# A change to a kernel

A Trainium2 kernel in raw Bass. Each change is traced through the code before it is run; then its result is given, and at the end why.

## The inputs

From the reference program:

~~~python
D_MODEL = 1024
BATCH = 1
SEQ = 1024
DEPTH = 2
DEC_BATCH = 1
DEC_SEQ = 64
PAST_LEN = 2048
CHUNK = 64
N_EVEN = (DEPTH + 1) // 2
N_ODD = DEPTH // 2
PLE_DIM = 256
D_A = D_MODEL // 2
CONV_W = 3
H_F = 8
HD_F = 64
D_F = H_F * HD_F
D_MIX = D_A + D_F
IN_COLS = 3 * D_A + 3 * D_F + H_F
IN_SPLITS = (D_A, 2 * D_A, 3 * D_A, 3 * D_A + D_F, 3 * D_A + 2 * D_F, 3 * D_A + 3 * D_F)
QBLK = 128
HD_R = 64
H_R = D_MODEL // HD_R
LORA_W = 64
LORA_A = 64
LORA_G = 128
D_FF = -(-8 * D_MODEL // (3 * 256)) * 256
NORM_EPS = 1e-6
GN_EPS = 64e-5
L2_EPS = 1e-12
NEG_INF = -1e30
RWKV_NAMES = ('r_mu', 'r_w_r', 'r_w_k', 'r_w_v', 'r_w_o', 'r_w0', 'r_w1', 'r_w2', 'r_a0', 'r_a1', 'r_a2',
              'r_g1', 'r_g2', 'r_k_k', 'r_k_a', 'r_r_k', 'r_ln_w', 'r_ln_b')
kernel_name = 'hybrid_conv_fox_rwkv7_stream_step'
~~~

The reference program's inputs, by name, type and shape:

~~~text
x_prompt: float32 [1, 1024, 1024]
x_sample: float32 [1, 64, 1024]
p_prompt: float32 [2, 1, 1024, 256]
p_sample: float32 [2, 1, 64, 256]
cache_k: float32 [1, 1, 2048, 8, 64]
cache_v: float32 [1, 1, 2048, 8, 64]
cache_logf: float32 [1, 1, 2048, 8]
state_conv: float32 [1, 1, 2, 512]
state_shift: float32 [1, 1, 1024]
state_wkv: float32 [1, 1, 16, 64, 64]
mix_norm_pre: float32 [2, 1024]
mix_norm_post: float32 [2, 1024]
ffn_norm_pre: float32 [2, 1024]
ffn_norm_post: float32 [2, 1024]
e_w_in: float32 [1, 1024, 3080]
e_b_f: float32 [1, 8]
e_conv_w: float32 [1, 3, 512]
e_w_out: float32 [1, 1024, 1024]
r_mu: float32 [1, 6, 1024]
r_w_r: float32 [1, 1024, 1024]
r_w_k: float32 [1, 1024, 1024]
r_w_v: float32 [1, 1024, 1024]
r_w_o: float32 [1, 1024, 1024]
r_w0: float32 [1, 1024]
r_w1: float32 [1, 1024, 64]
r_w2: float32 [1, 64, 1024]
r_a0: float32 [1, 1024]
r_a1: float32 [1, 1024, 64]
r_a2: float32 [1, 64, 1024]
r_g1: float32 [1, 1024, 128]
r_g2: float32 [1, 128, 1024]
r_k_k: float32 [1, 1024]
r_k_a: float32 [1, 1024]
r_r_k: float32 [1, 16, 64]
r_ln_w: float32 [1, 1024]
r_ln_b: float32 [1, 1024]
f_w_gate: float32 [2, 1024, 2816]
f_w_up: float32 [2, 1024, 2816]
f_w_down: float32 [2, 2816, 1024]
ple_norm: float32 [2, 1024]
ple_gate: float32 [2, 1024, 1024]
ple_proj: float32 [2, 256, 1024]
~~~

## The kernel

This version passes the check below. Parts that the changes do not touch are left out, as marked.

~~~python
from contextlib import ExitStack, contextmanager
import numpy as np
import concourse.bass as bass
from concourse import mybir
F32 = mybir.dt.float32
F32R = mybir.dt.float32r
BF16 = mybir.dt.bfloat16
U8 = mybir.dt.uint8
ALU = mybir.AluOpType
ACT = mybir.ActivationFunctionType
AX_X = mybir.AxisListType.X
P = 128
# ... lines 13 to 24 left out
HF = 8
# ... lines 26 to 31 left out
NPAIR = HR // 2
C = 64
# ... lines 34 to 49 left out
V = {n: i for i, n in enumerate(VEC)}
NV = len(VEC)
CST = {"ident": (0, P), "ones": (P, P), "pair": (2 * P, P), "causal": (3 * P, P), "causal2": (4 * P, C),
       "gram_even": (4 * P + C, P), "gram_odd": (5 * P + C, P), "ident2": (6 * P + C, C)}
NCST = 6 * P + 2 * C
LEVELS = (1, 2, 4, 8, 16, 32)
NL = len(LEVELS) - 1
class Tally:
    def __init__(self, engine):
        self.engine, self.n, self.per, self.i = engine, {}, {}, None
    def val(self, name, off=0):
        base = self.n.get(name, 0) + off
        if self.per.get(name):
            return self.i * self.per[name] + base
        return base
    def some(self, name, off=0):
        return bool(self.per.get(name)) or self.n.get(name, 0) + off > 0
    def up(self, name, k=1):
        self.n[name] = self.n.get(name, 0) + k
        return self.val(name)
    @contextmanager
    def loop(self, times, **per):
        before = dict(self.n)
        with self.engine.Fori(0, times) as i:
            self.i, self.per = i, per
            yield i
        for name in self.n.keys() | per.keys():
            moved = self.n.get(name, 0) - before.get(name, 0)
            assert moved == per.get(name, 0), (self.engine, name, moved, per.get(name, 0))
            self.n[name] = self.n.get(name, 0) + moved * (times - 1)
        self.i, self.per = None, {}
# ... lines 81 to 93 left out
def build_trunk(nc, I, O, stop=99):
    ctx = ExitStack()
    with ctx:
        def sb(name, shape, dt=F32):
            return ctx.enter_context(nc.sbuf_tensor(name, shape, dt))
        def sem(name):
            return ctx.enter_context(nc.semaphore(name))
# ... lines 101 to 125 left out
        ps = ctx.enter_context(nc.psum_tensor("ps", [P, 8, 512], F32))
# ... lines 127 to 155 left out
        Lb = [{n: B[:, 4 * u + j, :] for j, n in enumerate("rkwa")} for u in range(2)]
# ... lines 157 to 161 left out
        def part(cols):
            nonlocal o_
            o_ += NPAIR * cols
            return Bf[:, o_ - NPAIR * cols:o_].rearrange("p (a n) -> p a n", a=NPAIR)
        ZB, ZV = [part(3 * C) for _ in range(2)], [part(3 * C) for _ in range(2)]
        ZA = [part(3 * C) for _ in range(4)]
        Gs, AB, Ms = [part(2 * P) for _ in range(2)], [part(C) for _ in range(2)], [part(C) for _ in range(2)]
        BK, UV, BKUV = [], [], []
        for _ in range(2):
            BK.append(part(P))
            UV.append(part(P))
# ... lines 173 to 175 left out
        ST, MT, Y = (Tf[:, NPAIR * C * j:NPAIR * C * (j + 1)].rearrange("p (a n) -> p a n", a=NPAIR)
                     for j in range(3))
        MT_BANK, PU_BANK, OUT_BANK, PREP_BANK = 2, 3, 5, 6
        def four_of(bank, half):
            return ps[:, bank, 256 * half:256 * half + 256].rearrange("p (a n) -> p a n", a=4)
        eLC = sb("eLC", [P, NPAIR, NCHUNK + 1])
        def k(name):
            o, n = CST[name]
            return cst[:, o:o + n]
# ... lines 185 to 188 left out
        def pset(s):
            return ps[:, NCH * s:NCH * s + NCH, 0:CH]
# ... lines 191 to 199 left out
        names = ["setup", "held", "x_in", "mm_done", "read0", "read1", "w_used", "wl_ready", "xh_ready", "xl_ready", "h_out", "h_in", "sq_ready", "sq_used", "rs_ready",
# ... lines 201 to 206 left out
                 "zi0", "zi1", "z_dup", "g_done", "g_ready", "m_init", "tok_done", "tok_read", "n_done", "n_ready", "mt_done", "mt_ready", "a_done", "a_ready", "u_done", "u_ready", "st_done", "oo_done", "oo_read", "st_read", "m_ready", "m0_ready", "y_done", "y_ready",
                 "z_done", "t_done", "m_first", "c_done", "c_ready", "c_u", "c_st", "c_in", "chunk_done", "st_ready", "state_in", "state_out", "pa_done", "pb_done",
                 "y_out0", "y_out1", "y_in", "y_used", "mid_ready", "mid_hi", "mid_split", "o_all", "l_in", "l_out", "dve_p", "act_p", "pool_p", "gn_ready"]
        S = {n: sem(n) for n in names}
# ... lines 211 to 214 left out
        def _(sp):
# ... lines 216 to 234 left out
            with t.loop(2, chunk=4) as i:
                for j in range(4):
                    chunk(I["wout"][bass.ds(i * 4 + j, 1)].rearrange("a p n -> (a p) n"), KT * P)
            def channel_mixer(l):
                for half in range(2):
                    with t.loop(HALF // 2, chunk=4) as i:
# ... lines 241 to 244 left out
                    with t.loop(KT // 2, chunk=4) as i:
# ... lines 246 to 252 left out
                with t.loop(KT // 2, chunk=4) as i:
# ... lines 254 to 265 left out
            with t.loop(3 * KT // 4, chunk=4) as i:
                for j in range(4):
                    chunk(I["wrkv"][bass.ds(i * 4 + j, 1)].rearrange("a p n -> (a p) n"), KT * P)
            with t.loop(2, chunk=4) as i:
# ... lines 270 to 273 left out
        def _(pe):
# ... lines 275 to 277 left out
            def unit(chunks, xs, cols=P, rows=P, ws=None):
# ... lines 279 to 281 left out
                for count in chunks:
# ... lines 283 to 287 left out
                    for j in range(count):
                        for c in range(NCH):
                            ins = nc.tensor.matmul(
                                ps[0:cols, NCH * s + c, 0:CH], W[0:rows, slot, j * cols:(j + 1) * cols],
# ... lines 292 to 296 left out
            def split_unit(xh, xl, cols=P, arriving=False, chunks=(KT,), mids=False):
# ... lines 298 to 300 left out
                for count in chunks:
# ... lines 302 to 305 left out
                    for j in range(count):
# ... lines 307 to 311 left out
                        for n, (w, x) in enumerate(((wh, xh), (wh, xl), (wl, xh))):
                            for c in range(NCH):
                                ins = nc.tensor.matmul(ps[0:cols, NCH * s + c, 0:CH], w[:, j * cols:(j + 1) * cols],
# ... lines 315 to 320 left out
            def sums(lhs, x):
# ... lines 322 to 324 left out
                for c in range(NCH):
                    ins = nc.tensor.matmul(ps[:, NCH * s + c, 0:CH], lhs, x[:, c * CH:(c + 1) * CH],
# ... lines 327 to 331 left out
            def norm_direct():
# ... lines 333 to 336 left out
                for j in range(KT):
                    pe.wait_ge(S["sq_ready"], base + j + 1)
                    for c in range(NCH):
                        ins = nc.tensor.matmul(ps[:, NCH * s + c, 0:CH], k("ones"), TM[:, j % 2, c * CH:(c + 1) * CH],
# ... lines 341 to 343 left out
                pe.sem_inc(S["sq_used"], 1)
# ... lines 345 to 347 left out
            def split_units(count, xh, xl):
                for j in range(4):
                    split_unit(xh, xl, arriving=(j == 0))
                with t.loop(count // 4 - 1, chunk=4, w_used=4, wl_ready=4, wh=4, mm_done=4, read0=2, read1=2,
# ... lines 352 to 354 left out
            def dense8(count):
                with t.loop(count // 4, chunk=4, w_used=4, mm_done=4, read0=2, read1=2, w0=16, w1=16, w2=16, w3=16):
# ... lines 357 to 363 left out
            for tt in range(9):
# ... lines 365 to 368 left out
                for j in range(KT):
                    if tt == 0:
                        pe.wait_ge(S["xl_ready"], t.up("xl_ready"))
                    for m, (x, w) in enumerate(((xh, wvh3), (xh, wvl3), (xl, wvh3))):
                        ins = nc.tensor.matmul(ps[0:n, NCH * s, :], x[j][:, c0:c0 + n], w[:, j, :],
# ... lines 374 to 376 left out
            with t.loop(2, chunk=4, w_used=4, wl_ready=4, wh=4, mm_done=4, read0=2, read1=2, w0=16, w1=16, w2=16, w3=16):
                for j in range(4):
                    split_unit(xh, xl)
            split_unit(xh, xl, cols=HF)
            for j in range(3 * NA):
                split_unit(xh, xl)
            def s_set(u):
                return ps[:, 2 * (u % 2):2 * (u % 2) + 2, :]
            PTp = [ps[:, 4 + b, :] for b in range(2)]
            def scores(u, b):
                qb, h = u // 2, u % 2
                r = slice(C * h, C * h + C)
# ... lines 389 to 398 left out
                nc.tensor.matmul(st[:, (nk - P) // 512, o:o + P], identb[:, :], causb[:, 0:P],
                                 start=False, stop=True, skip_group_check=True).then_inc(S["s_done"], 1)
                t.up("s_done")
            def turn_exp(u):
                pe.wait_ge(S["e_ready"], t.up("e_ready"))
                for blk in range(u // 2 + 1):
                    ins = nc.tensor.transpose(PTp[blk // 4][:, P * (blk % 4):P * (blk % 4) + P],
                                              EXP[u % 2][:, P * blk:P * blk + P], k("ident"))
                ins.then_inc(S["pt_done"], 1)
                t.up("pt_done")
            def values(u, b):
# ... lines 410 to 415 left out
                for blk in range(qb + 1):
                    ins = nc.tensor.matmul(ps[:, 6 + h, 0:C], PT[u % 2][:, P * blk:P * blk + P],
# ... lines 418 to 420 left out
            def turn():
                pe.wait_ge(S["o_read"], t.val("o_done"))
                nc.tensor.transpose(ps[:, 7, 0:P], OT, k("ident")).then_inc(S["ot_done"], 1)
# ... lines 424 to 426 left out
            with t.loop(2, s_done=32, e_ready=32, pt_done=32, o_done=32, ot_done=16, staged=2):
# ... lines 428 to 440 left out
            with t.loop(2, s_done=6, e_ready=2, pt_done=6, o_done=2, ot_done=2, staged=2, kv_in0=64, kv_in1=64):
                for b in range(2):
# ... lines 443 to 446 left out
                    for piece in range(3):
                        pe.wait_ge(S["s_read"], t.val("s_done", -1))
                        st = ps[:, 2 * (piece % 2):2 * (piece % 2) + 2, :]
# ... lines 450 to 459 left out
                    for part in range(3):
                        pe.wait_ge(S["pt_read"], t.val("pt_done"))
                        pe.sem_inc(S["held"], 1)
                        for blk in range(8 * part, min(17, 8 * part + 8)):
                            n = P if blk < 16 else C
                            ins = nc.tensor.transpose(PTp[blk % 8 // 4][0:n, P * (blk % 4):P * (blk % 4) + P],
                                                      Es[:, P * blk:P * blk + n], k("ident"))
# ... lines 467 to 470 left out
                    for h in range(2):
                        r = slice(C * h, C * h + C)
                        for blk in range(17):
                            n = P if blk < 16 else C
                            vb = Vc[:, blk, r] if blk < 16 else Vn[0:C, r]
                            ins = nc.tensor.matmul(ps[r, 6, 0:C], PTL[0:n, P * blk + C * h:P * blk + C * h + C], vb,
                                                   start=(blk == 0), stop=(blk == 16), skip_group_check=True)
# ... lines 478 to 481 left out
                    pe.sem_inc(S["held"], 1)
                    nc.tensor.transpose(ps[0:C, 7, 0:P], OTs, k("ident")).then_inc(S["ot_done"], 1)
# ... lines 484 to 489 left out
            def channel_mixer():
# ... lines 491 to 496 left out
                for half in range(2):
# ... lines 498 to 500 left out
                    with t.loop(HALF // 2, chunk=4, w_used=4, wl_ready=4, wh=4, mm_done=4, read0=2, read1=2,
# ... lines 502 to 508 left out
                    with t.loop(KT // 2 - 1, chunk=4, w_used=4, wl_ready=4, wh=4, mm_done=2, read0=1, read1=1,
# ... lines 510 to 523 left out
                with t.loop(KT // 2 - 1, chunk=4, w_used=4, wl_ready=2, wh=2, mm_done=4, read0=2, read1=2,
# ... lines 525 to 534 left out
            def lora(b, first, rows, out):
                pe.wait_ge(S["xn_ready"], t.up("xn_ready", KT))
                unit([KT], X[b], cols=rows)
# ... lines 538 to 544 left out
                for m in range(KT):
                    s, mm, rd = t.unit()
                    pe.wait_ge(S[f"read{s}"], t.val(f"read{s}", -1))
                    for c in range(NCH):
                        ins = nc.tensor.matmul(ps[:, NCH * s + c, 0:CH], W[0:rows, slot, m * P:(m + 1) * P],
                                               out[0:rows, c * CH:(c + 1) * CH], start=True, stop=True)
                        if m == 0 and c == 0:
                            first_use(ins)
                    ins.then_inc(S["mm_done"], 1)
            lora(0, 0, C, B[:, 16, :])
            lora(1, 0, C, B[:, 17, :])
            lora(0, 0, P, B[:, 16, :])
            for n in range(2):
                pe.wait_ge(S["xn_ready"], t.up("xn_ready", KT))
                xs = X[(n + 1) % 2]
                dense8(KT)
            pe.wait_ge(S["xn_ready"], t.up("xn_ready", KT))
            xs = X[1]
            with t.loop(2, mm_done=12, read0=6, read1=6, key_sq=4, rk_ready=4, chunk=4, w_used=4, w0=16, w1=16, w2=16, w3=16):
                for u in range(4):
                    pe.wait_ge(S["key_sq"], t.up("key_sq"))
                    sums(k("pair"), TM[:, 1, :])
                    unit([KT], xs)
                    pe.wait_ge(S["rk_ready"], t.up("rk_ready"))
# ... lines 569 to 574 stand in the diff
                pe.wait_ge(S[name], t.up(name, n))
                pe.sem_inc(S["held"], 1)
            def full_clock(n):
                for _ in range(n):
                    nc.tensor.matmul(ps[:, 0, :], k("ident"), cst[:, 0:4 * P], start=True, stop=True)
            def gram(c, g):
                if g == 0:
                    await_("z_dup")
                    pe.wait_ge(S["tok_read"], t.val("tok_read"))
                else:
                    pe.wait_ge(S["g_ready"], t.val("g_done"))
                pe.sem_inc(S["held"], 1)
                for p, a, h, r in heads(g):
                    ins = nc.tensor.matmul(ps[:, PREP_BANK + h, P * a:P * a + P],
                                           ZB[c % 2][r, p, C * h:C * h + P], ZA[c % 4][r, p, C * h:C * h + P],
                                           start=True, stop=True)
                ins.then_inc(S["g_done"], 1)
                t.up("g_done")
            def turn_n(c, g):
                await_("g_ready")
                pe.wait_ge(S["n_ready"], t.val("n_done"))
                pe.wait_ge(S["oo_read"], t.val("oo_read", 1))
                pe.sem_inc(S["held"], 1)
                t.up("n_done")
                for p, a, h, r in heads(g):
                    o = P * h + C - C * h
                    ins = nc.tensor.matmul(ps[r, OUT_BANK, 256 * g + C * a:256 * g + C * a + C],
                                           Gs[c % 2][r, p, o:o + C], k("ident")[r, r], start=True, stop=True)
                ins.then_inc(S["n_done"], 1)
            def token_major(c, g):
                pe.wait_ge(S["tok_read"], t.val("tok_read"))
                pe.wait_ge(S["g_ready"], t.val("g_done"))
                pe.sem_inc(S["held"], 1)
                for p, a, h, r in heads(g):
                    for j, z in enumerate((ZB[c % 2], ZV[c % 2])):
                        o = P * a + C * j
                        ins = nc.tensor.transpose(ps[:, PREP_BANK + h, o:o + C], z[r, p, C * h:C * h + P],
# ... lines 612 to 625 stand in the diff
                        await_("m_ready")
                for p, a, h, r in heads(g):
                    ins = nc.tensor.matmul(ps[r, g, C * a:C * a + C], AB[c % 2][r, p, :], Ms[c % 2][r, p, :],
# ... lines 629 to 636 stand in the diff
                                           start=True, stop=True)
                ins.then_inc(S["z_done"], 1)
            def pu(g, a, r):
                return ps[r, PU_BANK + g, C * a:C * a + C]
            def from_state(c, g):
# ... lines 642 to 653 stand in the diff
                for p, a, h, r in heads(g):
                    ins = nc.tensor.matmul(pu(g, a, r), Ms[c % 2][r, p, :], P1[r, p, :], start=True, stop=True,
                                           skip_group_check=True)
                ins.then_inc(S["u_done"], 1)
            def outputs(c, g):
                await_("u_ready")
# ... lines 660 to 672 stand in the diff
                    ins = nc.tensor.matmul(pu(g, a, r), BK[c % 2][:, p, r], UV[c % 2][:, p, r],
                                           start=True, stop=True, skip_group_check=True)
# ... lines 675 to 711 stand in the diff
                z(4, 1)
                if prepare:
                    turn_n(c + 2, 0)
            pe.wait_ge(S["st_ready"], 1)
            pe.wait_ge(S["z_dup"], t.val("z_dup", 1))
            full_clock(5)
            gram(0, 0)
            gram(0, 1)
            turn_n(0, 0)
            turn_n(0, 1)
# ... lines 722 to 729 stand in the diff
                if l == 3:
                    gram(1, 1)
                z(l, 1)
            turn_n(1, 0)
            with t.loop(3, z_dup=4, g_done=8, g_ready=8, tok_read=16, n_done=8, m_first=8, m_ready=8 * NL, n_ready=8, mt_ready=8 * NL,
                        y_ready=8 * NL, c_in=8, a_ready=8, u_ready=8, oo_read=8):
                for c in range(4):
                    chunk(c)
            for c in range(12, NCHUNK):
                chunk(c, prepare=c + 2 <= NCHUNK)
            for g in range(2):
                await_("m_ready")
            full_clock(11)
            pe.wait_ge(S["state_in"], 16)
            for g in range(2):
                from_state(NCHUNK, g)
            for g in range(2):
                solve(NCHUNK, g)
            for g in range(2):
                outputs(NCHUNK, g)
                to_state(NCHUNK, g)
            for g in range(2):
                await_("c_in")
# ... lines 753 to 765 left out
        def _(act):
# ... lines 767 to 780 left out
            def copy_unit(dst, cols=P, func=ACT.Copy, **kw):
                s, mm, rd = t.unit()
                act.wait_ge(S["mm_done"], mm)
                nc.scalar.activation(c3(dst)[0:cols], pset(s)[0:cols], func, **kw).then_inc(S[f"read{s}"], 1)
                return s, rd
            def upper(src, dst):
                for j in range(KT):
                    act.wait_ge(S["normed"], t.up("normed"))
                    nc.scalar.activation(dst[j], src[j], ACT.Copy).then_inc(S["xh_ready"], 1)
            def upper_of_block():
                for j in range(KT):
                    nc.scalar.activation(Br[:, j, :], B[:, 8 + j, :], ACT.Copy).then_inc(S["xh_ready"], 1)
# ... lines 793 to 802 left out
            for tt in range(9):
# ... lines 804 to 806 left out
                nc.scalar.activation(Vt[0:n, tt, :], ps[0:n, NCH * s, :], ACT.Copy).then_inc(S[f"read{s}"], 1)
            with t.loop(2, mm_done=4, read0=2, read1=2) as i:
# ... lines 809 to 811 left out
            for c in range(NA):
# ... lines 813 to 816 left out
                nc.scalar.activation(c3(TM[:, 0, :]), pset(s), ACT.Copy).then_inc(S[f"read{s}"], 1)
# ... lines 818 to 828 left out
            PTp = ps[:, 4:6, :].rearrange("p b n -> p (b n)")
# ... lines 830 to 836 left out
            def turned(u):
# ... lines 838 to 841 left out
                nc.scalar.activation(PT[u % 2][:, 0:n], PTp[:, 0:n], ACT.Copy).then_inc(S["pt_read"], 1)
                t.up("pt_read")
            def output_block(pair, qb):
                act.wait_ge(S["ot_done"], t.up("ot_done"))
                nc.scalar.activation(B[:, bass.ds(pair + 12, 1), P0 + P * qb:P0 + P * qb + P].rearrange("p a n -> p (a n)"),
                                     ps[:, 7, 0:P], ACT.Copy).then_inc(S["ot_read"], 1)
                t.up("ot_read")
            with t.loop(2, p_ready=32, e_ready=32, pt_done=32, pt_read=32, o_done=32, ot_done=16, ot_read=16) as i:
# ... lines 850 to 861 left out
            with t.loop(2, p_ready=2, e_ready=2, pt_done=6, pt_read=6, o_done=2, ot_done=2, ot_read=2) as i:
                for b in range(2):
                    exp(0, EXPS[b], SUMS)
                    for part in range(3):
                        act.wait_ge(S["pt_done"], t.up("pt_done"))
                        act.wait_ge(S["o_done"], t.val("o_done"))
                        if part < 2:
                            nc.scalar.activation(PTL[:, 1024 * part:1024 * part + 1024], PTp[:, :],
                                                 ACT.Copy).then_inc(S["pt_read"], 1)
                        else:
                            nc.scalar.activation(PTL[0:C, 2048:2048 + P], PTp[0:C, 0:P],
                                                 ACT.Copy).then_inc(S["pt_read"], 1)
# ... lines 874 to 876 left out
                    for h in range(2):
                        ins = nc.scalar.activation(
                            B[C * h:C * h + C, bass.ds(i * 2 + (12 + b), 1), S0:T].rearrange("p a n -> p (a n)"),
                            ps[0:C, 7, C * h:C * h + C], ACT.Copy)
                    ins.then_inc(S["ot_read"], 1)
                    t.up("ot_read")
            def output_tiles(count):
                log_and_exp()
                for j in range(count):
                    s, mm, rd = t.unit()
                    act.wait_ge(S["mm_done"], mm)
                    nc.scalar.activation(c3(A[:, j, :]), pset(s), ACT.Copy).then_inc(S[f"read{s}"], 1)
# ... lines 889 to 896 left out
            def channel_mixer(l):
# ... lines 898 to 902 left out
                def mid_tiles(i, j, at, first=False):
# ... lines 904 to 911 left out
                    nc.scalar.activation(hi, TM[:, j, :], ACT.Copy).then_inc(S["mid_hi"], 1)
                    t.up("mid_hi")
                for half in range(2):
# ... lines 915 to 918 left out
                    with t.loop(HALF // 2, mm_done=4, read0=2, read1=2, mid_ready=2, mid_hi=2) as i:
                        for j in range(2):
                            mid_tiles(i, 1 - j, 1 + j)
                    if half == 0:
                        for j in range(KT):
# ... lines 924 to 929 left out
                            nc.scalar.activation(c3(TM[:, j % 2, :]), pset(s), ACT.Copy).then_inc(S[f"read{s}"], 1)
# ... lines 931 to 940 left out
                with t.loop(KT // 2, mm_done=4, read0=2, read1=2, h_ready=2) as i:
# ... lines 942 to 959 left out
            def mix(n):
                for kt in range(KT):
# ... lines 962 to 964 left out
                    nc.scalar.activation(TM[:, j, :], A[:, kt, :], ACT.Copy,
# ... lines 966 to 977 left out
            def stage(func=ACT.Copy, bias=None):
                with t.loop(2, mm_done=4, read0=2, read1=2, xs0=16, xs1=16, xs2=16, xs3=16) as i:
# ... lines 980 to 996 left out
            hidden(17, C, ACT.Copy)
# ... lines 998 to 1008 left out
            with t.loop(2, l_in0=2 * 64, l_in1=2 * 64, act_p=16, dve_p=8, mm_done=12, read0=6, read1=6, key_scaled=4,
                        key_sq=4, key_max=4, key_log=4, xs0=16, xs1=16, xs2=16, xs3=16) as i:
                for u in range(4):
                    pair, key, L = i * 4 + u, key2[u % 2], Lb[u % 2]
                    act.wait_ge(S[f"l_in{u % 2}"], t.up(f"l_in{u % 2}", 64))
                    nc.scalar.activation(key, L["k"], ACT.Copy,
# ... lines 1015 to 1018 left out
                    nc.scalar.activation(L["w"], L["w"], ACT.Copy, scale=-DECAY).then_inc(S["act_p"], 1)
# ... lines 1020 to 1022 left out
                    nc.scalar.activation(TM[:, 3, :], TM[:, 3, :], ACT.Ln).then_inc(S["key_log"], 1)
                    act.wait_ge(S["key_log"], t.up("key_log"))
                    nc.scalar.activation(TM[:, 3, :], TM[:, 3, :], ACT.Exp, scale=-0.5).then_inc(S["key_rn"], 1)
                    act.wait_ge(S["dve_p"], t.up("dve_p"))
                    nc.scalar.activation(expL, cumL, ACT.Exp).then_inc(S["act_p"], 1)
                    nc.scalar.activation(expnL, cumL, ACT.Exp, scale=-1.0).then_inc(S["act_p"], 1)
                    act.wait_ge(S["act_p"], t.up("act_p"))
                    t.up("act_p")
                    for c0, n, o in ((P0, NCHUNK, 0), (S0, 1, NCHUNK)):
                        nc.scalar.activation(eLC[:, bass.ds(pair, 1), o:o + n].rearrange("p a n -> p (a n)"),
                                             expL[:, c0 + C - 1:c0 + C * n:C], ACT.Copy)
                    act.wait_ge(S["dve_p"], t.up("dve_p"))
                    nc.scalar.activation(L["w"], L["w"], ACT.Exp).then_inc(S["act_p"], 1)
                    t.up("act_p")
                    s, mm, rd = t.unit()
                    act.wait_ge(S["mm_done"], mm)
                    act.wait_ge(S[f"xs{u}"], t.val(f"xs{u}"))
                    t.up(f"xs{u}", 16)
                    nc.scalar.activation(c3(B[:, 18 + u, :]), pset(s), ACT.Copy).then_inc(S[f"read{s}"], 1)
                    s, mm, rd = t.unit()
                    act.wait_ge(S["mm_done"], mm)
# ... lines 1044 to 1052 stand in the diff
            def token_major(c, g):
                act.wait_ge(S["tok_done"], t.up("tok_done"))
                for h in range(2):
                    nc.scalar.activation(BKUV[c % 2][:, 4 * g:4 * g + 4, :, C * h:C * h + C],
                                         ps[:, PREP_BANK + h, :].rearrange("p (a j n) -> p a j n", a=4, j=2),
                                         ACT.Copy).then_inc(S["tok_read"], 1)
            def from_state(g):
                act.wait_ge(S["a_done"], t.up("a_done"))
                nc.scalar.activation(P1[:, 4 * g:4 * g + 4, :], half_of(PU_BANK + g, 0), ACT.Copy).then_inc(S["a_ready"], 1)
            def solved(c, g):
                act.wait_ge(S["u_done"], t.up("u_done"))
                for h in range(2):
                    r = slice(C * h, C * h + C)
                    ins = nc.scalar.activation(UV[c % 2][r, 4 * g:4 * g + 4, r], half_of(PU_BANK + g, 0)[r], ACT.Copy)
                ins.then_inc(S["u_ready"], 1)
            def outputs(g, at):
                act.wait_ge(S["oo_done"], t.up("oo_done"))
                cols = slice(at, at + C) if isinstance(at, int) else bass.ds(at, C)
# ... lines 1071 to 1095 stand in the diff
            act.sem_inc(S["oo_read"], 1)
            for g in range(2):
                turned_n(0, g)
            for g in range(2):
# ... lines 1100 to 1108 stand in the diff
                chunk(c, P0 + C * c, prepare=c + 2 <= NCHUNK)
            for g in range(2):
                from_state(g)
            for g in range(2):
                solved(NCHUNK, g)
            for g in range(2):
                outputs(g, S0)
            def mean(i):
                t.unit()
            mean(0)
            for i in range(NPAIR):
                if i + 1 < NPAIR:
                    mean(i + 1)
                if i == 0:
                    act.wait_ge(S["state_out"], 1)
                act.wait_ge(S["mean_in"], i + 1)
                if i:
                    act.wait_ge(S["mm_done"], mm)
                nc.scalar.activation(TM[:, 1, :], B[:, 6 + i % 2, :], ACT.Square).then_inc(S["dev_sq"], 1)
                s, mm, rd = t.unit()
                act.wait_ge(S["mm_done"], mm)
# ... lines 1130 to 1139 left out
        def _(dve):
# ... lines 1141 to 1221 left out
            nc.vector.tensor_copy(identb[:, :], k("ident"))
# ... lines 1223 to 1291 left out
            sc = ps[:, :, :].rearrange("p b n -> p (b n)")
            with t.loop(2, s_done=32, s_read=32, p_ready=32, e_ready=32, o_done=32, o_read=32, ot_done=16, ptd=32,
                        dve_step=32, bias_in0=32, bias_in1=32) as i:
                for b in range(2):
                    dve.wait_ge(S[f"bias_in{b}"], t.up(f"bias_in{b}", 32))
                    for u in range(18):
                        if u < 16:
# ... lines 1299 to 1304 left out
                            dve.sem_inc(S["held"], 1)
# ... lines 1306 to 1313 left out
                        if u >= 2:
                            w = u - 2
                            out_scaled(w, SUMS + w % 4, OT[:, C * (w % 2):C * (w % 2) + C], ps[:, 6 + w % 2, 0:C], w // 2)
                            if w % 2:
                                t.up("ot_done")
            with t.loop(2, s_done=6, s_read=6, p_ready=2, e_ready=2, o_done=2, o_read=2, ot_done=2, dve_step=2,
                        kv_in0=64, kv_in1=64) as i:
                for b in range(2):
                    OTs = SM[b][:, 2 * P + C:3 * P]
                    dve.wait_ge(S[f"kv_in{b}"], t.up(f"kv_in{b}", 64))
                    for piece in range(3):
                        n = 1024 if piece < 2 else C
                        dve.wait_ge(S["s_done"], t.up("s_done"))
                        dve.sem_inc(S["held"], 1)
# ... lines 1328 to 1335 left out
                    out_scaled(0, SUMS, OTs, ps[:, 6, 0:C], 0)
                    t.up("ot_done")
            t.up("h_in", 16)
            def channel_mixer(l):
# ... lines 1340 to 1345 left out
                def mid_tile(i, j, at, last=False):
# ... lines 1347 to 1358 left out
                    dve.sem_inc(S["mid_ready"], 1)
# ... lines 1360 to 1363 left out
                for half in range(2):
# ... lines 1365 to 1367 left out
                    with t.loop(HALF // 2 - 1, mm_done=4, read0=2, read1=2, chunk=4, w0=16, w1=16, w2=16, w3=16, wl_ready=4,
# ... lines 1369 to 1407 left out
                with t.loop(KT // 2 - 1, mm_done=4, read0=2, read1=2, h_ready=2, chunk=4, w0=16, w1=16, w2=16, w3=16,
# ... lines 1409 to 1416 left out
            for g, c in enumerate((S0 - PAD - 1, T - 1)):
# ... lines 1418 to 1426 left out
            for order, n in enumerate((1, 4, 5, 0, 2, 3)):
# ... lines 1428 to 1446 left out
            with t.loop(2, l_in0=2 * 64, l_in1=2 * 64, act_p=16, dve_p=8, mm_done=12, read0=6, read1=6, dve_step=12,
                        key_rn=4, key_scaled=4, rk_ready=4, rn_used=4, pair_stored=4, sum_stored=4, pair_done=4) as i:
                for u in range(4):
# ... lines 1450 to 1464 left out
                    dve.sem_inc(S["key_max"], 1)
# ... lines 1466 to 1479 left out
                    for dst, x, y in zip(chunks(bk_out), tokens(tmpA), tokens(expnL)):
                        nc.vector.tensor_tensor(dst, x, y, ALU.mult)
                    for dst, x, y in zip(chunks(bk_out, o=C), tokens(L["k"]), tokens(expnL)):
                        nc.vector.tensor_tensor(dst, x, y, ALU.mult)
                    dve.wait_ge(S["act_p"], t.up("act_p"))
                    for dst, x, y in zip(chunks(ar_out), tokens(key), tokens(L["w"])):
                        ins = stt(dst, x, -1.0, y, ALU.mult, ALU.mult)
                    ins.then_inc(S["pair_done"], 1)
                    dve.wait_ge(S["pair_done"], t.up("pair_done"))
                    t.skip(2)
            dve.wait_ge(S["pair_stored"], t.up("pair_stored"))
            dve.wait_ge(S["mm_done"], t.val("mm_done"))
            for u in range(2):
                nc.vector.memset(ZV[u], 0.0)
            for c in (0, S0 - PAD):
                nc.vector.memset(A[:, :, c:c + PAD], 0.0)
            def four(ap, n=C):
                return ap.rearrange("p (a n) -> p a n", a=1).to_broadcast([ap.shape[0], 4, n])
            nc.vector.memset(ST, 0.0).then_inc(S["st_ready"], 1)
            dve.wait_ge(S["st_ready"], 1)
            for j in range(2):
# ... lines 1501 to 1514 stand in the diff
                if g == 0:
                    dve.wait_ge(S["m_init"], t.up("m_init"))
                    dve.sem_inc(S["held"], 1)
                dve.wait_ge(S["g_done"], t.up("g_done"))
                dve.sem_inc(S["held"], 1)
                for h in range(2):
                    r = slice(C * h, C * h + C)
                    ins = nc.vector.copy_predicated(Ms[c % 2][r, 4 * g:4 * g + 4, :], four(lvl[r, 0, :]),
                                                    gram_bank(h)[r, :, C - C * h:P - C * h])
                ins.then_inc(S["m_first"], 1)
            def masked(c, g, h):
                ins = nc.vector.tensor_tensor(Gs[c % 2].rearrange("p a (h n) -> p a h n", h=2)[:, 4 * g:4 * g + 4, h, :],
                                              gram_bank(h), four(k("gram_odd" if h else "gram_even"), P), ALU.mult)
                if h:
                    ins.then_inc(S["g_ready"], 1)
            def new_state(at, g):
                st = ST[:, 4 * g:4 * g + 4, :]
                dve.wait_ge(S["st_done"], t.up("st_done"))
                nc.vector.tensor_tensor(st, half_of(PU_BANK + g, 0), st, ALU.add).then_inc(S["st_read"], 1)
                dve.wait_ge(S["st_read"], t.up("st_read"))
                nc.vector.tensor_tensor(st, st, eLC[:, 4 * g:4 * g + 4, at].to_broadcast([P, 4, C]),
# ... lines 1536 to 1562 stand in the diff
                if prepare:
                    first_m(m, 1)
                    masked(m, 1, 0)
                    masked(m, 1, 1)
                take_z(n, 4, 1)
            for g in range(2):
# ... lines 1569 to 1577 stand in the diff
                    masked(1, 0, 1)
                take_z(0, l, 0)
                if l == 3:
                    first_m(1, 1)
# ... lines 1582 to 1588 stand in the diff
                chunk(c, slice(c, c + 1), prepare=c + 2 <= NCHUNK)
            for g in range(2):
                new_state(slice(NCHUNK, NCHUNK + 1), g)
            def mean(i):
                s, mm, rd = t.unit()
                dve.wait_ge(S["mm_done"], mm)
                if i >= 2:
                    dve.wait_ge(S["gn_ready"], i - 1)
                stt(c3(B[:, 6 + i % 2, :]), pset(s), -1.0 / C, c3(A[:, i, :]), ALU.mult, ALU.add).then_inc(S[f"read{s}"], 1)
                dve.wait_ge(S[f"read{s}"], rd)
                dve.sem_inc(S["mean_in"], 1)
            mean(0)
            for i in range(NPAIR):
                if i + 1 < NPAIR:
                    mean(i + 1)
                bonus, vv, gate = (B[:, 3 * (i % 2) + j, :] for j in range(3))
                dev, out = B[:, 6 + i % 2, :], B[:, 8 + i, :]
                dve.wait_ge(S[f"gn_in{i % 2}"], t.up(f"gn_in{i % 2}", 64))
                step(nc.vector.tensor_tensor(vv, bonus, vv, ALU.mult))
                t.unit()
                dve.wait_ge(S["rs_ready"], t.up("rs_ready"))
# ... lines 1610 to 1615 left out
        def _(pool):
# ... lines 1617 to 1660 left out
            def stage_sample(i):
                b = i % 2
                sm = SM[b]
                for h in range(2):
                    r = slice(C * h, C * h + C)
# ... lines 1666 to 1713 left out
            def finish_y():
                pool.wait_ge(S["h_ready"], 48)
                pool.sem_inc(S["held"], 1)
# ... lines 1717 to 1719 left out
            if stop < 2:
                pool.wait_ge(S["h_ready"], 24)
                pool.sem_inc(S["held"], 1)
# ... lines 1723 to 1729 left out
            def keep(name):
                with t.loop(2, mm_done=4, read0=2, read1=2, xs0=16, xs1=16, xs2=16, xs3=16) as i:
                    for j in range(4):
                        s, mm, rd = t.unit()
                        pool.wait_ge(S[f"read{s}"], rd)
                        pool.sem_inc(S["held"], 1)
# ... lines 1736 to 1751 left out
            pool.sem_inc(S["sum_stored"], 1)
            pool.sem_inc(S["pair_stored"], 1)
            for i in range(NPAIR):
# ... lines 1755 to 1765 left out
                pool.sem_inc(S["sum_stored"], 1)
# ... lines 1767 to 1772 left out
                pool.sem_inc(S["pair_stored"], 1)
# ... lines 1774 to 1777 left out
            def load_chunk(c, at):
                for src, dst, n in ((d_bk, ZB[c % 2][:, :, 0:P], P), (d_ar, ZA[c % 4][:, :, C:C + P], P),
                                    (d_v, ZV[c % 2][:, :, C:P], C)):
                    cols = slice(at * n, at * n + n) if isinstance(at, int) else bass.ds(at * n, n)
                    pool.dma_start(dst, src.rearrange("a p n -> p a n")[:, :, cols]).then_inc(S[f"zi{c % 2}"], 16)
            def double_chunk(c):
                pool.wait_ge(S[f"zi{c % 2}"], t.up(f"zi{c % 2}", 48))
                pool.sem_inc(S["held"], 1)
                nc.gpsimd.tensor_copy(ZB[c % 2][:, :, P:P + C], ZB[c % 2][:, :, 0:C])
                nc.gpsimd.tensor_copy(ZA[c % 4][:, :, 0:C], ZA[c % 4][:, :, P:P + C]).then_inc(S["z_dup"], 1)
            def init_m(c):
                nc.gpsimd.tensor_copy(Ms[c % 2], k("ident2").rearrange("p (a n) -> p a n", a=1)
                                      .to_broadcast([P, NPAIR, C])).then_inc(S["m_init"], 1)
            def chunk(c, at, prepare=True, load=True):
                pool.wait_ge(S["u_done"], t.up("u_done", 2))
                pool.sem_inc(S["held"], 1)
                if prepare:
                    init_m(c + 2)
                pool.wait_ge(S["tok_done"], t.up("tok_done", 2))
                pool.sem_inc(S["held"], 1)
# ... lines 1798 to 1806 left out
            pool.wait_ge(S["tok_done"], t.up("tok_done", 2))
            load_chunk(2, 2)
            double_chunk(2)
            with t.loop(3, u_done=8, tok_done=8, zi0=96, zi1=96) as i:
# ... lines 1811 to 1815 left out
            store(O["wkv"][:, 0], ST)
            pool.wait_ge(S["out_done"], t.val("out_done"))
            pool.dma_start(ST, I["wkv"]).then_inc(S["state_in"], 16)
            pool.wait_ge(S["c_in"], 4 + 2 * NCHUNK)
            store(O["wkv"][:, 1], ST)
            for i in range(NPAIR):
                if i == 2:
                    pool.wait_ge(S["out_done"], t.val("out_done"))
                    pool.sem_inc(S["state_out"], 1)
# ... lines 1825 to 1847 left out
        same = (i[:, None] % C) // (2 * n) == i[None, :] // (2 * n)
# ... lines 1849 to 1853 left out
def kernel(**inputs):
# ... lines 1855 to 1863 left out
    def tiles(w, cols=P):
        kk, m = w.shape
        return w.reshape(kk // P, P, m // cols, cols).transpose(2, 1, 0, 3).reshape(m // cols, P, -1)
# ... lines 1867 to 1913 left out
    feed, ins = {}, {}
# ... lines 1915 to 1917 left out
        ins[n] = nc.dram_tensor("in_" + n, a.shape, mybir.dt.from_np(a.dtype), kind="ExternalInput").ap()
# ... lines 1919 to 1932 left out
    heads = lambda a, n: np.ascontiguousarray(a).reshape(1, 1, n, HF, C)
    groups = []
    for g, (n, y, kk, vv, c0) in enumerate(((SEQ, y_p, k_p, v_p, P0), (DEC, y_s, k_s, got["v_s"], S0))):
        groups.append((np.ascontiguousarray(y)[None], heads(kk, n), heads(vv, n),
# ... lines 1937 to 1942 left out
~~~

## The check

Each version is built for the chip and then run in the instruction-level simulator with its race detector on. The run must end, and the outputs must be finite and agree with the reference within bounds. A version can fail by a data race, a semaphore race, a deadlock, NaN or inf, wrong values, a read of memory that it has not written, or a refusal by the build. The simulator fills memory that was never written with NaN and refuses most reads of bytes that still belong to an earlier tile.

## Change 1, to the kernel above

~~~diff
--- before.py
+++ after.py
@@ -569,6 +569,7 @@
                     sums(k("pair"), TM[:, 2, :])
             for s in range(2):
                 pe.wait_ge(S[f"read{s}"], t.val(f"read{s}"))
+            halves = (slice(0, C), slice(C, P))
             def heads(g):
                 return [(4 * g + a, a, h, slice(C * h, C * h + C)) for a in range(4) for h in range(2)]
             def await_(name, n=1):
@@ -612,14 +613,8 @@
                                                   k("ident")[r, r])
                 ins.then_inc(S["tok_done"], 1)
                 t.up("tok_read", 2)
-            def m_and_y(c, l, g):
+            def y(c, l, g):
                 await_("m_first" if l == 0 else "m_ready")
-                if g:
-                    await_("mt_ready")
-                for p, a, h, r in heads(g):
-                    ins = nc.tensor.matmul(ps[r, MT_BANK, 256 * g + C * a:256 * g + C * a + C], Ms[c % 2][r, p, :],
-                                           k("ident")[r, r], start=True, stop=True)
-                ins.then_inc(S["t_done"], 1)
                 if l == 0:
                     await_("n_ready")
                     if c:
@@ -629,8 +624,7 @@
                                            start=True, stop=True)
                 ins.then_inc(S["y_done"], 1)
             def z(l, g):
-                if g:
-                    await_("mt_ready")
+                await_("mt_ready")
                 await_("y_ready")
                 for p, a, h, r in heads(g):
                     ins = nc.tensor.matmul(ps[r, g, 256 + C * a:256 + C * a + C], MT[r, p, :], Y[r, p, :],
@@ -642,12 +636,16 @@
                 await_("c_in")
                 pe.wait_ge(S["tok_read"], t.val("tok_read"))
                 pe.sem_inc(S["held"], 1)
-                for p, a, h, r in heads(g):
-                    o = P * h + C - C * h
-                    nc.tensor.matmul(pu(g, a, r), Gs[c % 2][:, p, o:o + C], UV[c % 2][:, p, r],
-                                     start=True, stop=False, skip_group_check=True)
-                    ins = nc.tensor.matmul(pu(g, a, r), ZA[c % 4][r, p, C:2 * C], ST[r, p, :],
-                                           start=False, stop=True, skip_group_check=True)
+                for a in range(4):
+                    p = 4 * g + a
+                    for j in range(2):
+                        for h, r in enumerate(halves):
+                            q, o = halves[(h + j) % 2], P * h + C - C * h
+                            nc.tensor.matmul(pu(g, a, r), Gs[c % 2][q, p, o:o + C], UV[c % 2][q, p, r],
+                                             start=j == 0, stop=False, skip_group_check=True)
+                    for r in halves:
+                        ins = nc.tensor.matmul(pu(g, a, r), ZA[c % 4][r, p, C:2 * C], ST[r, p, :],
+                                               start=False, stop=True, skip_group_check=True)
                 ins.then_inc(S["a_done"], 1)
             def solve(c, g):
                 await_("a_ready")
@@ -660,13 +658,16 @@
                 await_("oo_read")
                 pe.wait_ge(S["n_ready"], t.val("n_done"))
                 pe.sem_inc(S["held"], 1)
-                for p, a, h, r in heads(g):
-                    o = P * h + C * h
-                    out = ps[r, OUT_BANK, 256 * g + C * a:256 * g + C * a + C]
-                    nc.tensor.matmul(out, UV[c % 2][:, p, r], Gs[c % 2][:, p, o:o + C],
-                                     start=True, stop=False, skip_group_check=True)
-                    ins = nc.tensor.matmul(out, ST[r, p, :], ZA[c % 4][r, p, 0:C],
-                                           start=False, stop=True, skip_group_check=True)
+                for a in range(4):
+                    p, cols = 4 * g + a, slice(256 * g + C * a, 256 * g + C * a + C)
+                    for j in range(2):
+                        for h, r in enumerate(halves):
+                            q, o = halves[(h + j) % 2], P * h + C * h
+                            nc.tensor.matmul(ps[r, OUT_BANK, cols], UV[c % 2][q, p, r], Gs[c % 2][q, p, o:o + C],
+                                             start=j == 0, stop=False, skip_group_check=True)
+                    for r in halves:
+                        ins = nc.tensor.matmul(ps[r, OUT_BANK, cols], ST[r, p, :], ZA[c % 4][r, p, 0:C],
+                                               start=False, stop=True, skip_group_check=True)
                 ins.then_inc(S["oo_done"], 1)
             def to_state(c, g):
                 for p, a, h, r in heads(g):
@@ -675,37 +676,37 @@
                 ins.then_inc(S["st_done"], 1)
             def chunk(c, prepare=True):
                 n = c + 1
-                m_and_y(n, 0, 0)
+                y(n, 0, 0)
                 turn_n(n, 1)
                 from_state(c, 0)
-                m_and_y(n, 0, 1)
+                y(n, 0, 1)
                 z(0, 0)
                 from_state(c, 1)
                 z(0, 1)
-                m_and_y(n, 1, 0)
+                y(n, 1, 0)
                 solve(c, 0)
-                m_and_y(n, 1, 1)
+                y(n, 1, 1)
                 z(1, 0)
                 solve(c, 1)
                 token_major(n, 0)
                 z(1, 1)
-                m_and_y(n, 2, 0)
+                y(n, 2, 0)
                 outputs(c, 0)
-                m_and_y(n, 2, 1)
+                y(n, 2, 1)
                 z(2, 0)
                 to_state(c, 0)
                 token_major(n, 1)
                 z(2, 1)
-                m_and_y(n, 3, 0)
+                y(n, 3, 0)
                 outputs(c, 1)
-                m_and_y(n, 3, 1)
+                y(n, 3, 1)
                 z(3, 0)
                 if prepare:
                     gram(c + 2, 0)
                 z(3, 1)
-                m_and_y(n, 4, 0)
+                y(n, 4, 0)
                 to_state(c, 1)
-                m_and_y(n, 4, 1)
+                y(n, 4, 1)
                 z(4, 0)
                 if prepare:
                     gram(c + 2, 1)
@@ -722,8 +723,8 @@
             token_major(0, 0)
             token_major(0, 1)
             for l in range(NL):
-                m_and_y(0, l, 0)
-                m_and_y(0, l, 1)
+                y(0, l, 0)
+                y(0, l, 1)
                 if l == 2:
                     gram(1, 0)
                 z(l, 0)
@@ -1044,9 +1045,9 @@
                     nc.scalar.activation(c3(TM[:, 2, :]), pset(s), ACT.Copy).then_inc(S[f"read{s}"], 1)
             def half_of(bank, o):
                 return ps[:, bank, o:o + 256].rearrange("p (a n) -> p a n", a=4)
-            def turned_m(g):
-                act.wait_ge(S["t_done"], t.up("t_done"))
-                nc.scalar.activation(MT[:, 4 * g:4 * g + 4, :], half_of(MT_BANK, 256 * g), ACT.Copy).then_inc(S["mt_ready"], 1)
+            def take_y(g):
+                act.wait_ge(S["y_done"], t.up("y_done"))
+                nc.scalar.activation(Y[:, 4 * g:4 * g + 4, :], half_of(g, 0), ACT.Copy).then_inc(S["y_ready"], 1)
             def turned_n(c, g):
                 act.wait_ge(S["n_done"], t.up("n_done"))
                 nc.scalar.activation(AB[c % 2][:, 4 * g:4 * g + 4, :], half_of(OUT_BANK, 256 * g), ACT.Copy).then_inc(S["n_ready"], 1)
@@ -1071,25 +1072,25 @@
                 nc.scalar.activation(A[:, 4 * g:4 * g + 4, cols], half_of(OUT_BANK, 256 * g), ACT.Copy).then_inc(S["oo_read"], 1)
             def chunk(c, at, prepare=True):
                 n = c + 1
-                turned_m(0)
+                take_y(0)
                 turned_n(n, 1)
                 from_state(0)
-                turned_m(1)
+                take_y(1)
                 from_state(1)
-                turned_m(0)
+                take_y(0)
                 solved(c, 0)
-                turned_m(1)
+                take_y(1)
                 solved(c, 1)
                 token_major(n, 0)
-                turned_m(0)
+                take_y(0)
                 outputs(0, at)
-                turned_m(1)
+                take_y(1)
                 token_major(n, 1)
-                turned_m(0)
+                take_y(0)
                 outputs(1, at)
-                turned_m(1)
-                turned_m(0)
-                turned_m(1)
+                take_y(1)
+                take_y(0)
+                take_y(1)
                 if prepare:
                     turned_n(c + 2, 0)
             act.wait_ge(S["st_ready"], 1)
@@ -1100,9 +1101,9 @@
                 token_major(0, g)
             for l in range(NL):
                 for g in range(2):
-                    turned_m(g)
+                    take_y(g)
             turned_n(1, 0)
-            with t.loop(3, t_done=8 * NL, n_done=8, tok_done=8, a_done=8, u_done=8, oo_done=8) as i:
+            with t.loop(3, y_done=8 * NL, n_done=8, tok_done=8, a_done=8, u_done=8, oo_done=8) as i:
                 for c in range(4):
                     chunk(c, i * (4 * C) + (P0 + C * c))
             for c in range(12, NCHUNK):
@@ -1501,14 +1502,23 @@
                 dve.sem_inc(S["c_in"], 1)
             def half_of(bank, o):
                 return ps[:, bank, o:o + 256].rearrange("p (a n) -> p a n", a=4)
-            def take_y(g):
-                dve.wait_ge(S["y_done"], t.up("y_done"))
-                nc.vector.tensor_copy(Y[:, 4 * g:4 * g + 4, :], half_of(g, 0)).then_inc(S["y_ready"], 1)
+            def turn_m(c, g):
+                nc.vector.transpose(MT[:, 4 * g:4 * g + 4, :].rearrange("p a n -> p (a n)"),
+                                    Ms[c % 2][:, 4 * g:4 * g + 4, :].rearrange("p a n -> p (a n)")).then_inc(S["mt_ready"], 1)
+            def turn_first(c, g):
+                dve.wait_ge(S["m_first"], t.up("m_first"))
+                dve.sem_inc(S["held"], 1)
+                turn_m(c, g)
             def take_z(c, l, g):
                 dve.wait_ge(S["z_done"], t.up("z_done"))
                 dve.sem_inc(S["held"], 1)
                 nc.vector.copy_predicated(Ms[c % 2][:, 4 * g:4 * g + 4, :], four(lvl[:, l + 1, :]),
                                           half_of(g, 256)).then_inc(S["m_ready"], 1)
+                t.up("m_ready")
+                if l + 1 < NL:
+                    dve.wait_ge(S["m_ready"], t.val("m_ready"))
+                    dve.sem_inc(S["held"], 1)
+                    turn_m(c, g)
             def gram_bank(h):
                 return ps[:, PREP_BANK + h, :].rearrange("p (a n) -> p a n", a=4)
             def first_m(c, g):
@@ -1536,27 +1546,21 @@
                                         ALU.mult).then_inc(S["c_in"], 1)
             def chunk(c, at, prepare=True):
                 n, m = c + 1, c + 2
+                turn_first(n, 0)
+                turn_first(n, 1)
                 for l in range(2):
-                    take_y(0)
-                    take_y(1)
                     take_z(n, l, 0)
                     take_z(n, l, 1)
-                take_y(0)
-                take_y(1)
                 take_z(n, 2, 0)
                 new_state(at, 0)
                 take_z(n, 2, 1)
-                take_y(0)
-                take_y(1)
                 take_z(n, 3, 0)
                 if prepare:
                     first_m(m, 0)
                 take_z(n, 3, 1)
-                take_y(0)
                 if prepare:
                     masked(m, 0, 0)
                 new_state(at, 1)
-                take_y(1)
                 if prepare:
                     masked(m, 0, 1)
                 take_z(n, 4, 0)
@@ -1569,9 +1573,9 @@
                 first_m(0, g)
                 masked(0, g, 0)
                 masked(0, g, 1)
+            for g in range(2):
+                turn_first(0, g)
             for l in range(NL):
-                take_y(0)
-                take_y(1)
                 if l == 2:
                     first_m(1, 0)
                     masked(1, 0, 0)
@@ -1582,7 +1586,7 @@
                     masked(1, 1, 0)
                     masked(1, 1, 1)
                 take_z(0, l, 1)
-            with t.loop(3, g_done=8, m_init=4, y_done=8 * NL, z_done=8 * NL, st_done=8, st_read=8) as i:
+            with t.loop(3, g_done=8, m_init=4, m_first=8, m_ready=8 * NL, z_done=8 * NL, st_done=8, st_read=8) as i:
                 for c in range(4):
                     chunk(c, bass.ds(i * 4 + c, 1))
             for c in range(12, NCHUNK):
~~~

### Trace

1. Hunks in order.
- PE: adds `halves`.
- PE `m_and_y` becomes `y`: drops the matmul of `Ms` against ident into `MT_BANK`, the `t_done` increment and `if g: await_("mt_ready")`.
- PE `z`: awaits `mt_ready` for both g.
- PE `from_state`, `outputs`: the K=128 matmul is split into two K=64 matmuls over `q`; heads interleaved; banks `PU_BANK + g`, `OUT_BANK`.
- PE `chunk` and prologue: renames.
- ACT: `turned_m` becomes `take_y` (waits `y_done`, bank g columns 0:256 to `Y`, increments `y_ready`); loop tally `y_done=40`.
- DVE: `take_y` removed; `turn_m` (`nc.vector.transpose` of `Ms` into `MT`, increments `mt_ready`), `turn_first`; `take_z` turns after levels 0 to 3; tallies `m_first=8`, `m_ready=40`.

2. Counts, NL = 5. Per chunk DVE raises `mt_ready` 2 times in `turn_first` and 4 × 2 in `take_z`: 10. PE awaits it once per `z`: 10, 40 per trip, equal to `mt_ready=8 * NL`. ACT calls `take_y` 10 times per chunk. DVE `t.up("m_ready")` runs 10 per chunk, `t.up("m_first")` 2. All tallies agree. Prologue: `turn_first(0, 0)` waits `m_first` 1, `(0, 1)` waits 2; chunk 0 waits 3 and 4, raised earlier by `first_m(1, ·)` on the same engine. Each of these semaphores has one producer engine.

3. Is the block transpose the true transpose? The Trainium skill, "VectorE: DVE Perf Modes", states that this transpose works on independent 32×32 blocks only. Operands are [128, 256] SBUF, both dimensions multiples of 32. Per head `Ms` is 64×64. `same = (i % C) // (2n) == i // (2n)` bounds level n to blocks of size 2n. `Ms` starts as ident2; `first_m` applies `lvl[0]` (n=1), `take_z(l)` applies `lvl[l+1]`. The last turn follows l=3, level n=16, blocks of 32. Level n=32 is written at l=4 and never turned (`l + 1 < NL`). Off-diagonal 32-blocks are zero in every turned matrix, so the values match. The remaining mask lines are left out.

4. `MT` write against PE's read. The turn in `take_z(l, g)` follows `z_done` of `z(l, g)`, the last reader of that half. `turn_first(n, g)` follows `take_z(·, 4, g)` of the previous chunk in DVE order, which waited `z_done`. `Ms` read-after-write is closed by `dve.wait_ge(S["m_ready"], t.val("m_ready"))` and the `m_first` wait. The next `copy_predicated` on `Ms` waits `z_done`, whose `z` awaited that turn's `mt_ready`. Pool's `init_m` follows `u_done`, later than `z(4)`, which consumed the last turn.

5. Banks 0 and 1 now have three users: PE, ACT (columns 0:256), DVE (256:512). For one g: `y(l)` → `y_done` → ACT read → `y_ready` → `z(l)` → `z_done` → DVE read → `m_ready` → `y(l+1)`. At l=0 of the next chunk the printed fragment `if c: await_("m_ready")` covers `take_z(4, g)`. In the prologue `full_clock(5)` writes bank 0 before any `y`, on the same queue. ACT's write of `Y` follows `y_done` of `y(l+1, g)`, later than `z(l, g)` completed. The chain is strict per bank.

6. Cycle check. PE in `chunk`: `y(n,0,0)`, `turn_n`, `from_state(c,0)`, `y(n,0,1)`, `z(0,0)`. ACT: `take_y(0)`, `turned_n`, `from_state(0)`, `take_y(1)`, matching producer order. Later: PE `y(1,0)`, `solve(c,0)`, `y(1,1)`, `z(1,0)`, `solve(c,1)`, `token_major`; ACT `take_y(0)`, `solved`, `take_y(1)`, `solved`, `token_major`. Same order through `outputs`. `turn_first` waits only on DVE's own increments, already issued. No cycle appears.

7. Removed waits. `if g: await_("mt_ready")` kept the second PE write to bank 2 from ACT's read of the first half; bank 2 has no user left here. `t_done` has neither producer nor waiter.

8. Accumulation flags in `from_state`, g=0, a=0, bank 3, columns 0:64. Issue order: (j0,h0) q=0:64, out 0:64, start; (j0,h1) q=64:128, out 64:128, start; (j1,h0) q=64:128, out 0:64, add; (j1,h1) q=0:64, out 64:128, add; then `ZA`/`ST` with rows 0:64 to out 0:64, and rows 64:128 to out 64:128. The Trainium skill, "PSUM — Partial Sum Buffer", states that a start clears bits over the bank only on the quadrants written. h0 owns quadrants 0-1, h1 quadrants 2-3, so the two open groups do not clear each other. a=1 (columns 64:128) through a=3 (192:256) start after the previous group closed. Both q halves are summed, so on a serial machine the sum equals the old K=128 product. `outputs` follows the same pattern in bank 5, columns 256g + 64a.

9. Operand legality. `Gs[q, p, o:o+C]` and `UV[q, p, r]` are [64, 64], both starting at partition 0 or 64; output starts at 0 or 64. `o` is 64 or 128 in `from_state`, 0 or 192 in `outputs`, inside 256. Tile positions (0,64) and (64,0) are 64-aligned. The same bytes are read as before, so no unwritten read is added.

10. Are PE's own writes kept apart? The same PSUM page states that different row tiles cannot access one bank at once, that software must synchronise them, and that two such writes of one tiling mode into one bank × quadrant raise the collision. It also states that matmuls start and complete in program order; that does not forbid overlap, and row tiles run concurrently. From step 8, out 0:64 of bank 3 is written by row tile 0 (j0,h0), then two instructions later by row tile 64 (j1,h0), then by row tile 0 again (`ZA`, h0). Out 64:128 sees row tiles 64, 0, 64. No wait or `then_inc` lies between them; the only increment is the final `a_done`. In the old code these quadrants saw a K=128 matmul followed by a K=64 one, and the K=64 pairs elsewhere (`y`, `z`, `solve`, `turn_n`) tie row tile h to quadrants of h. `gram` and `token_major`, whose outputs span 128 partitions from two row tiles, use `PREP_BANK + h`, one bank per row tile. The new code is the first printed place where two disjoint row tiles write one bank × quadrant. The interleaving puts one matmul between them, which is spacing, not ordering. It is met in `from_state(0, 0)` of the first `chunk`, and again in `outputs` on bank 5.

11. Weighing. Counts, transposes, flags and cross-engine order close in steps 2 to 9. One fault stands: step 10, unsynchronised row tiles 0 and 64 into bank 3, quadrants 0-1, present on every run of the first chunk. Whether the build refuses this or the detector reports it, the Trainium skill does not say; by kind it is a PSUM bank conflict. The forecast is a data race in `from_state`.

Verdict before the run: it fails with a data race (chance of passing: 36 in 100).

### Result

The version failed with a data race.

~~~text
PsumBankConflict: PSUM bank conflict (core 0): PE WRITE(ps) and the earlier PE WRITE(ps) both use PSUM bank 3, partitions 0-31, and nothing orders them: the earlier instruction is PE instruction #9820 and engine PE is only synchronized with PE instructions through #9803. PSUM collision: two Tensor Engine matmuls from different row tiles (stationary operands at SBUF partitions 0 and 64, tiling mode 64x64) write the same PSUM bank quadrant (partitions 0-63 and 0-63) without ordering. The PE array runs different row tiles of one tiling mode concurrently; on trn2 this is NRT error 1004 (PSUM_COLLISION) at 4 or more fp32 columns per matmul and silently wrong sums at 1-2 columns.
Prior Instruction I-7100 :  PE Matmult out=[dt.float32@ps_set+1536:[[4096, 64], [1, 64]]] in=[dt.float32@B_set+19456:[[24024, 64], [1, 64]], dt.float32@B_set+12352:[[24024, 64], [1, 64]]] start_tensor_calc=True stop_tensor_calc=False tile_size=(64, 64) tile_position=(0, 0) 
Current Instruction I-7102 :  PE Matmult out=[dt.float32@ps_set+1536:[[4096, 64], [1, 64]]] in=[dt.float32@B_set+1556992:[[24024, 64], [1, 64]], dt.float32@B_set+1549888:[[24024, 64], [1, 64]]] start_tensor_calc=False stop_tensor_calc=False tile_size=(64, 64) tile_position=(64, 0) 
Prior Instruction Traceback:
  File 
~~~

## Trying a fix

Step 10 found it: prior I-7100 at tile position (0, 0) is `from_state`'s j=0 matmul, current I-7102 at (64, 0) its j=1 partner. Both write bank 3; earlier instruction #9820 lies beyond synchronized #9803. `outputs` shares the slip. Each needs a completion wait between row tiles. The traceback is cut.

~~~diff
--- before.py
+++ after.py
@@ -639,12 +639,17 @@
                 for a in range(4):
                     p = 4 * g + a
-                    for j in range(2):
-                        for h, r in enumerate(halves):
-                            q, o = halves[(h + j) % 2], P * h + C - C * h
-                            nc.tensor.matmul(pu(g, a, r), Gs[c % 2][q, p, o:o + C], UV[c % 2][q, p, r],
-                                             start=j == 0, stop=False, skip_group_check=True)
+                    for h, r in enumerate(halves):
+                        o = P * h + C - C * h
+                        nc.tensor.matmul(pu(g, a, r), Gs[c % 2][r, p, o:o + C], UV[c % 2][r, p, r],
+                                         start=a == 0, stop=False, skip_group_check=True)
                     for r in halves:
                         ins = nc.tensor.matmul(pu(g, a, r), ZA[c % 4][r, p, C:2 * C], ST[r, p, :],
-                                               start=False, stop=True, skip_group_check=True)
+                                               start=False, stop=False, skip_group_check=True)
+                ins.then_inc(S["t_done"], 1)
+                await_("t_done")
+                for p, a, h, r in heads(g):
+                    q, o = halves[1 - h], P * h + C - C * h
+                    ins = nc.tensor.matmul(pu(g, a, r), Gs[c % 2][q, p, o:o + C], UV[c % 2][q, p, r],
+                                           start=False, stop=True, skip_group_check=True)
                 ins.then_inc(S["a_done"], 1)
             def solve(c, g):
@@ -661,12 +666,18 @@
                 for a in range(4):
                     p, cols = 4 * g + a, slice(256 * g + C * a, 256 * g + C * a + C)
-                    for j in range(2):
-                        for h, r in enumerate(halves):
-                            q, o = halves[(h + j) % 2], P * h + C * h
-                            nc.tensor.matmul(ps[r, OUT_BANK, cols], UV[c % 2][q, p, r], Gs[c % 2][q, p, o:o + C],
-                                             start=j == 0, stop=False, skip_group_check=True)
+                    for h, r in enumerate(halves):
+                        o = P * h + C * h
+                        nc.tensor.matmul(ps[r, OUT_BANK, cols], UV[c % 2][r, p, r], Gs[c % 2][r, p, o:o + C],
+                                         start=a == 0, stop=False, skip_group_check=True)
                     for r in halves:
                         ins = nc.tensor.matmul(ps[r, OUT_BANK, cols], ST[r, p, :], ZA[c % 4][r, p, 0:C],
-                                               start=False, stop=True, skip_group_check=True)
+                                               start=False, stop=False, skip_group_check=True)
+                ins.then_inc(S["t_done"], 1)
+                await_("t_done")
+                for p, a, h, r in heads(g):
+                    q, o = halves[1 - h], P * h + C * h
+                    cols = slice(256 * g + C * a, 256 * g + C * a + C)
+                    ins = nc.tensor.matmul(ps[r, OUT_BANK, cols], UV[c % 2][q, p, r], Gs[c % 2][q, p, o:o + C],
+                                           start=False, stop=True, skip_group_check=True)
                 ins.then_inc(S["oo_done"], 1)
             def to_state(c, g):
@@ -734,5 +745,5 @@
             turn_n(1, 0)
             with t.loop(3, z_dup=4, g_done=8, g_ready=8, tok_read=16, n_done=8, m_first=8, m_ready=8 * NL, n_ready=8, mt_ready=8 * NL,
-                        y_ready=8 * NL, c_in=8, a_ready=8, u_ready=8, oo_read=8):
+                        y_ready=8 * NL, c_in=8, a_ready=8, u_ready=8, oo_read=8, t_done=16):
                 for c in range(4):
                     chunk(c)
~~~

Matching row tiles finish before `await_("t_done")`; crossed tiles follow. Existing `a_ready` and `oo_read` waits cover later writes to those banks. Four waits per chunk give `t_done=16` per trip. Only a=0 starts, so later columns overwrite on clear bits and crossed terms add. The main risks are those now interleaved groups and a hidden fault in the new transposes; the arithmetic and counts favour a pass. Chance of passing: 80 in 100.

The patched version passed the check.

The run confirms that one completion wait per call of `from_state` and `outputs` satisfies the detector and the output check; the patched version was not run on a chip. The patch cures the fault and keeps the K=64 split. It gives up the overlap of crossed with matching row tiles and the original interleaving. No run tested the `outputs` hunk or the change to `start=a == 0` alone. No further place needing repair is printed.

## Why change 1 failed

The rule is in the message and in the Trainium skill, "PSUM — Partial Sum Buffer": software must order writes of different row tiles of one tiling mode to one bank × quadrant. At 64 columns both give error 1004, so the fault is one of the chip too. Before the change, the K=64 matmuls of `from_state` and `outputs` sent row tile h only to the quadrants of h; the product of `Gs` and `UV`, which needs both row halves, was one K=128 matmul.

The trace in hindsight. Steps 8 and 10 decided it and hold. The result settles step 11's doubt: the build accepted the kernel and the race detector reported the conflict.

Step 3 rested on mask lines that are mostly left out. The patched version keeps `turn_m` and its values pass, so the block transpose is right for these inputs in the simulator. The failing run stopped before it could report the second site, `outputs` on bank 5. The message does not print the chunk; the first is likely.

To carry over. When a change makes matmuls with fewer than 128 rows write PSUM, as the K=64 halves of one contraction do here, list the stationary start partition and the bank × quadrant of each matmul. Two different row tiles of one tiling mode on the same bank × quadrant can collide unless a wait for the earlier matmul's completion or an explicit drain separates them.
